# A change to a kernel

A Trainium2 kernel in raw Bass. Each change is traced through the code before it is run; then its result is given, and at the end why.

## The inputs

From the reference program:

~~~python
D_MODEL = 2048
BATCH = 1
SEQ = 256
DEPTH = 1
HEAD_DIM = 128
N_HEADS = D_MODEL // HEAD_DIM
MOBA_HEADS = N_HEADS // 2
NSA_HEADS = N_HEADS - MOBA_HEADS
NSA_KV_GROUPS = 2
NSA_REP = NSA_HEADS // NSA_KV_GROUPS
MOBA_WIDTH = MOBA_HEADS * HEAD_DIM
NSA_WIDTH = NSA_HEADS * HEAD_DIM
NSA_KV_WIDTH = NSA_KV_GROUPS * HEAD_DIM
NSA_N_GATES = 3 * NSA_HEADS
IN_COLS = 4 * MOBA_WIDTH + 2 * NSA_WIDTH + 6 * NSA_KV_WIDTH + NSA_N_GATES
MOBA_BLOCK = 256
MOBA_TOPK = 3
MOBA_Q_CHUNK = 32
CMP_BLOCK = 32
CMP_STRIDE = 16
CMP_HIDDEN = 2 * HEAD_DIM
SEL_BLOCK = 64
SEL_TOPK = 8
WINDOW = 512
NSA_Q_CHUNK = 64
ROPE_THETA = 10000.0
EPS = 1e-6
kernel_name = 'hybrid_moba_nsa_layer'
_drawn_inputs = setup_inputs
def setup_inputs(seed: int = 0) -> dict:
    key = jax.random.key(seed)
    ks = jax.random.split(key, 13)
    f32 = jnp.float32
    def nrm(k, shape, fan_in):
        return jax.random.normal(k, shape, f32) * (fan_in ** -0.5)
    x = jax.random.normal(ks[0], (BATCH, SEQ, D_MODEL), f32)
    positions = jnp.broadcast_to(jnp.arange(SEQ, dtype=jnp.int32)[None, :], (BATCH, SEQ))
    w_in = nrm(ks[1], (DEPTH, D_MODEL, IN_COLS), D_MODEL)
    g_norm = 1.0 + 0.01 * jax.random.normal(ks[2], (DEPTH, D_MODEL), f32)
    pe_ck = 0.1 * jax.random.normal(ks[3], (DEPTH, CMP_BLOCK, HEAD_DIM), f32)
    pe_cv = 0.1 * jax.random.normal(ks[4], (DEPTH, CMP_BLOCK, HEAD_DIM), f32)
    w_ck1 = nrm(ks[5], (DEPTH, CMP_BLOCK * HEAD_DIM, CMP_HIDDEN), CMP_BLOCK * HEAD_DIM)
    w_ck2 = nrm(ks[6], (DEPTH, CMP_HIDDEN, HEAD_DIM), CMP_HIDDEN)
    w_cv1 = nrm(ks[7], (DEPTH, CMP_BLOCK * HEAD_DIM, CMP_HIDDEN), CMP_BLOCK * HEAD_DIM)
    w_cv2 = nrm(ks[8], (DEPTH, CMP_HIDDEN, HEAD_DIM), CMP_HIDDEN)
    g_out_moba = 1.0 + 0.01 * jax.random.normal(ks[9], (DEPTH, MOBA_WIDTH), f32)
    g_out_nsa = 1.0 + 0.01 * jax.random.normal(ks[10], (DEPTH, NSA_WIDTH), f32)
    w_out = nrm(ks[11], (DEPTH, D_MODEL, D_MODEL), D_MODEL)
    g_final = 1.0 + 0.01 * jax.random.normal(ks[12], (D_MODEL,), f32)
    return {'x': x, 'positions': positions, 'w_in': w_in, 'g_norm': g_norm,
            'pe_ck': pe_ck, 'pe_cv': pe_cv, 'w_ck1': w_ck1, 'w_ck2': w_ck2,
            'w_cv1': w_cv1, 'w_cv2': w_cv2, 'g_out_moba': g_out_moba,
            'g_out_nsa': g_out_nsa, 'w_out': w_out, 'g_final': g_final}
def setup_inputs(seed=0):
    import zlib
    import numpy as np
    out = dict(_drawn_inputs(seed))
    spreads = {}
    factors = {'g_norm': 4.292,
     'pe_ck': 7.078,
     'g_out_moba': 64.0,
     'g_out_nsa': 64.0,
     'g_final': 33.851,
     'pe_cv': 7.803}
    for name, (base, spread) in spreads.items():
        noise = np.random.default_rng([zlib.crc32(name.encode()), seed]).standard_normal(out[name].shape)
        drawn = base * np.exp(spread * noise) if base else spread * noise
        out[name] = jnp.asarray(drawn.astype(out[name].dtype))
    for name, factor in factors.items():
        out[name] = (out[name] * factor).astype(out[name].dtype)
    return out
~~~

## The kernel

This version passes the check below. Parts that the changes do not touch are left out, as marked.

~~~python
import concourse.bass as bass
from concourse import mybir
from contextlib import ExitStack
S, D, P, HD = 256, 2048, 128, 128
MT = S // P
KT = D // P
NH = 8
HW = NH * HD
CW = 512
UK = 4
UPC = KT // UK
HPC = CW // HD
NG, NGATE = 2, 24
NCMP, CL, CS, CH = 15, 32, 16, 256
SCALE = HD ** -0.5
EPS = 1e-6
NEG = -3.0e38
FLOOR = -1.0e38
HALF = HD // 2
# ... lines 20 to 29 left out
NPROJ = NC * UPC
OUT_UNITS = [(0, 0), (0, 1), (1, 0), (1, 1), (0, 2), (1, 2), (0, 3), (1, 3)] + [(c, g) for c in (2, 3) for g in range(4)]
NSLOT = NPROJ + len(OUT_UNITS)
OUT_DONE = [NPROJ + max(i for i, u in enumerate(OUT_UNITS) if u[0] == c) for c in range(3)]
OUT_SLOT = OUT_DONE[:2] + [OUT_DONE[2] + 2]
# ... lines 35 to 46 stand in the diff
KINDS = [c[0] for c in CHUNKS] + ["out"] * 4
ROPED = ("kv", "nq", "mq", "mk")
def act_reads(i):
    return sum(ACT_READS[k] for k in KINDS[:i + 1])
# ... lines 51 to 55 left out
def transpose_rounds():
    out = {}
    for i, (kind, _, n) in enumerate(CHUNKS):
        s = UPC * i + UPC
        if kind == "kc":
            out[s], out[s + 1] = ("kc", 0, i), ("kc", 1, i)
        elif kind == "kv":
            out[s] = ("kv", n, i)
        elif kind == "nq":
            for k, m in ((0, 0), (0, 1), (1, 0), (1, 1)):
                out[s + 2 * k + m] = (("raw", "rot")[k], (n, m), i)
        elif kind in ("mq", "mk"):
            out[s], out[s + 1] = (kind, (n, 0), i), (kind, (n, 1), i)
# ... lines 69 to 75 stand in the diff
JOBS = [(20 + 2 * h + b, "nsa", h, b) for h in range(8) for b in range(2)] + \
       [(36 + h, "moba", h, 0) for h in range(4)] + [(42 + h, "moba", 4 + h, 0) for h in range(4)]
JOB_AT = {j[0]: n for n, j in enumerate(JOBS)}
LAST_JOB_SLOT = JOBS[-1][0]
# ... lines 80 to 102 left out
def build_layer(nc, x, positions, inv_freq, w_in, g_norm, pe_ck, pe_cv, w_ck1, w_ck2, w_cv1, w_cv2,
                g_out_moba, g_out_nsa, w_out, g_final, out):
    F32, F32R, BF16, I32 = mybir.dt.float32, mybir.dt.float32r, mybir.dt.bfloat16, mybir.dt.int32
    ALU, ACT = mybir.AluOpType, mybir.ActivationFunctionType
    with ExitStack() as ctx:
        def sb(name, shape, dt=F32):
            return ctx.enter_context(nc.sbuf_tensor(name, shape, dt))
        def sem(name):
            return ctx.enter_context(nc.semaphore(name))
        xo = sb("xo", [P, MT, D])
        xT_hi, xT_lo = sb("xT_hi", [P, KT, S], F32R), sb("xT_lo", [P, KT, S], F32R)
# ... lines 114 to 130 left out
        crows, grows = pT[:, 1, 0:P], pT[0:16, 1, P:2 * P]
# ... lines 132 to 139 left out
        ccols = sb("ccols", [P, 96])
        invf, pos_i, pos_f = sb("invf", [P, HALF]), sb("pos_i", [P, MT], I32), sb("pos_f", [P, MT])
# ... lines 142 to 151 left out
        kcT, vpad = sb("kcT", [P, TP]), sb("vpad", [P, HPC, HD])
        ssy, rstdy = sb("ssy", [P, 2, MT, 2]), sb("rstdy", [P, 2, MT])
        ssf, ssf1, rstdf = sb("ssf", [P, MT, 4]), sb("ssf1", [P, MT]), sb("rstdf", [P, MT])
        def bank(name):
# ... lines 156 to 162 stand in the diff
        raw_in = [sem(f"raw_in{i}") for i in range(RAW)]
        ck_in = [sem(f"ck_in{i}") for i in range(2)]
        grow_in, crow_in, trig_in, wg_in, w2_in = sem("grow_in"), sem("crow_in"), sem("trig_in"), sem("wg_in"), sem("w2_in")
        acc_in, gfin_in, out_in = sem("acc_in"), sem("gfin_in"), sem("out_in")
        ident_ok, consts_ok, pool_step = sem("ident_ok"), sem("consts_ok"), sem("pool_step")
# ... lines 168 to 173 stand in the diff
        crows_T, x_round, unit_used, t_round = sem("crows_T"), sem("x_round"), sem("unit_used"), sem("t_round")
        ck_used, ck_sum, ck2_done = sem("ck_used"), sem("ck_sum"), sem("ck2_done")
        gates_done, gates_sum, last_done = sem("gates_done"), sem("gates_sum"), sem("last_done")
        scores_done, pt_done, pv_done, y_round = sem("scores_done"), sem("pt_done"), sem("pv_done"), sem("y_round")
        hi_ready, xhi_done, sq_done, trig_act = sem("hi_ready"), sem("xhi_done"), sem("sq_done"), sem("trig_act")
        act_read, ck_exp, ck2_out, gate_exp = sem("act_read"), sem("ck_exp"), sem("ck2_out"), sem("gate_exp")
        first_hi, quarters_ok, exp_done, pt_out, y_sq = sem("first_hi"), sem("quarters_ok"), sem("exp_done"), sem("pt_out"), sem("y_sq")
        yhi_done, fin_sq, fin_act = sem("yhi_done"), sem("fin_sq"), sem("fin_act")
        cols_ok, xg_done, lo_ready, dve_read = sem("cols_ok"), sem("xg_done"), sem("lo_ready"), sem("dve_read")
        dve_step, trig_arg, tables_ok = sem("dve_step"), sem("trig_arg"), sem("tables_ok")
        hid_ready, first_lo, gates_ok, xlo_odd = sem("hid_ready"), sem("first_lo"), sem("gates_ok"), sem("xlo_odd")
        s_read, negmax_ok, prob_ready, o_out = sem("s_read"), sem("negmax_ok"), sem("prob_ready"), sem("o_out")
        y_scaled, yg_done, ylo_done, ssf_ok, fin_dve = sem("y_scaled"), sem("yg_done"), sem("ylo_done"), sem("ssf_ok"), sem("fin_dve")
        t_out = sem("t_out")
        block = ctx.enter_context(nc.Block())
        def x_buf(r):
            q, m = r // 2, r % 2
            return Q[:, q * UK:(q + 1) * UK, m * P:(m + 1) * P]
        def unit_src(u):
            if u < NPROJ:
                col, g = CHUNKS[u // UPC][1], u % UPC
                src = w_in[0, g * UK * P:(g + 1) * UK * P, col:col + CW]
            else:
                c, g = OUT_UNITS[u - NPROJ]
                src = w_out[0, g * UK * P:(g + 1) * UK * P, c * CW:(c + 1) * CW]
            return src.rearrange("(k p) c -> p k c", p=P)
        def split_of(u):
            if u == NSLOT - 1:
                return [t[:, NH:KT, :].rearrange("p a t -> p (a t)").rearrange("p (k c) -> p k c", k=UK) for t in (xT_hi, xT_lo)]
            return w_hi[:, u % SPL], w_lo[:, u % SPL]
        @block.sync
        def _(sp):
            def x_quarter(q):
                sp.dma_start(xo[:, :, q * CW:(q + 1) * CW],
                             x[0, :, q * CW:(q + 1) * CW].rearrange("(m p) c -> p m c", p=P)).then_inc(x_in[q], 16)
            def unit(u):
                if u < 2 * FIRST:
                    sp.wait_ge(first_lo, UK * (u - RAW + 1))
                else:
                    sp.wait_ge(lo_ready, u - RAW - FIRST + 1)
                sp.dma_start(w_raw[:, u % RAW], unit_src(u)).then_inc(raw_in[u % RAW], 16)
            def first_unit(u, ks=range(UK)):
                for k in ks:
                    sp.dma_start(w_raw[:, u, k, :], unit_src(u)[:, k, :]).then_inc(first_in[u * UK + k], 16)
# ... lines 218 to 224 stand in the diff
                l0 = (c % 4) * 8
# ... lines 226 to 238 stand in the diff
                if u == RAW:
                    with nc.allow_non_contiguous_dma(reason="24 gate columns"):
                        sp.dma_start(wg[:, :, :], w_in[0, :, COL_G:COL_G + 32].rearrange("(k p) c -> p k c", p=P)).then_inc(wg_in, 16)
                if u == RAW + 1:
                    for n, w in enumerate((w_ck2, w_cv2)):
                        sp.dma_start(w2[:, n, :, :], w[0].rearrange("(t p) d -> p t d", p=P)).then_inc(w2_in, 16)
# ... lines 245 to 247 left out
                if u == 54:
                    sp.wait_ge(scores_done, len(JOBS))
                    sp.dma_start(acc, x[0].rearrange("(m p) c -> p m c", p=P)).then_inc(acc_in, 16)
                if u == 56:
                    sp.dma_start(g_fin, g_final.rearrange("(a d) -> a d", a=1).to_broadcast([P, D])).then_inc(gfin_in, 16)
            for m in range(MT):
                for h, done in enumerate((fin_act, fin_dve)):
                    sp.wait_ge(done, m + 1)
                    sp.dma_start(out[0, m * P:(m + 1) * P, h * HW:(h + 1) * HW], acc[:, m, h * HW:(h + 1) * HW]).then_inc(out_in, 16)
            sp.wait_ge(out_in, 32 * MT)
        @block.gpsimd
        def _(pool):
# ... lines 260 to 267 left out
            nc.gpsimd.memset(pT[:, 1, 0:P], 0.0).then_inc(crow_pad, 1)
# ... lines 269 to 271 left out
                nc.gpsimd.affine_select(out=mask[:, c0:c0 + P], in_=mask[:, c0:c0 + P], compare_op=ALU.is_ge, fill=NEG,
                                        base=0, pattern=[[-1, P]], channel_multiplier=1).then_inc(consts_ok, 1)
            link(nc.gpsimd.memset(sel[:, :], 0.0))
            for n in range(4):
# ... lines 276 to 287 stand in the diff
            pool.wait_ge(rstd_ok, 1)
            nc.gpsimd.tensor_scalar(nrstd[:, :], rstd[:, :], -1.0, None, ALU.mult).then_inc(rstd_ok, 1)
            for i, kind in enumerate(KINDS[:NC]):
# ... lines 291 to 304 left out
                elif kind == "z":
# ... lines 306 to 309 left out
                    for m in range(MT):
                        pool.wait_ge(dve_read, dve_reads(i - 1) + m + 1)
                        nc.gpsimd.tensor_tensor(xo[:, m, n * CW:(n + 1) * CW], xo[:, m, n * CW:(n + 1) * CW],
                                                z[:, m, :], ALU.mult).then_inc(y_done, 1)
                    if n % 2:
# ... lines 315 to 317 left out
                        link(nc.gpsimd.tensor_scalar(rstdy[:, h, :], rstdy[:, h, :], 1.0 / HW, EPS, ALU.mult, ALU.add))
                        nc.gpsimd.tensor_tensor(rstdy[:, h, :], rstdy[:, h, :], half_c[:, :], ALU.pow).then_inc(rstdy_ok, 1)
            pool.wait_ge(gfin_in, 16)
            for c in range(3):
                for m in range(MT):
                    pool.wait_ge(fin_sq, 2 * c + m + 1)
                    nc.gpsimd.tensor_tensor(acc[:, m, c * CW:(c + 1) * CW], acc[:, m, c * CW:(c + 1) * CW],
                                            g_fin[:, c * CW:(c + 1) * CW], ALU.mult).then_inc(gmul, 1)
            pool.wait_ge(ssf_ok, 2)
            for m in range(MT):
                pool.wait_ge(fin_sq, 7 + m)
                one = slice(m, m + 1)
                link(nc.gpsimd.tensor_scalar(ssf1[:, one], ssf[:, m, 3:4], 1.0 / D, ssf1[:, one], ALU.mult, ALU.add))
                nc.gpsimd.tensor_tensor(rstdf[:, one], ssf1[:, one], half_c[:, one], ALU.pow).then_inc(rstdf_ok, 1)
        @block.tensor
        def _(pe):
            def transpose4(bank_, srcs, done):
                for n, src in enumerate(srcs):
                    last = nc.tensor.transpose(bank_[:, n * P:(n + 1) * P], src, ident[:, :])
                last.then_inc(done, 1)
# ... lines 338 to 355 stand in the diff
                return nc.tensor.matmul(dst, a_lo, b_hi, start=False, stop=last)
            def operands(u, m, k):
                if u < NPROJ:
                    c, row, sh, sl = u // UPC, (u % UPC) * UK + k, xT_hi, xT_lo
                else:
                    c, g = OUT_UNITS[u - NPROJ]
                    row, sh, sl = (g * UK + k, ymT_hi, ymT_lo) if g < 2 else ((g - 2) * UK + k, xT_hi, xT_lo)
                    c += NC
                tok = slice(m * P, (m + 1) * P)
                wh, wl = split_of(u)
                return proj_b[c % 2][m][:, :], sh[:, row, tok], sl[:, row, tok], wh[:, k, :], wl[:, k, :]
            def bank_free(c):
                if c >= 2:
                    pe.wait_ge(act_read, act_reads(c - 2))
                    pe.wait_ge(dve_read, dve_reads(c - 2))
# ... lines 371 to 390 stand in the diff
                if m == 0 and k == 0 and u == FIRST:
                    pe.wait_ge(lo_ready, 1)
# ... lines 393 to 401 stand in the diff
                if u < UPC:
                    return first_unit(u)
                if u < NPROJ:
                    c, g = u // UPC, u % UPC
                else:
                    c, g = OUT_UNITS[u - NPROJ]
                    c += NC
# ... lines 409 to 414 stand in the diff
                        last = three_products(*operands(u, m, k), g == 0 and k == 0, g == UPC - 1 and k == UK - 1)
                last.then_inc(unit_used, 1)
            def last_chunk():
                bank_free(NC + 3)
                for m in range(MT):
                    for g in range(UPC):
                        if m == 0:
                            pe.wait_ge(lo_ready, LAST + g - FIRST + 1)
                        for k in range(UK):
                            last = three_products(*operands(LAST + g, m, k), g == 0 and k == 0, g == UPC - 1 and k == UK - 1)
                    last.then_inc(last_done, 1)
            def round_(slot):
# ... lines 427 to 434 left out
                else:
                    pe.wait_ge(cols_ok, 2)
                if kind == "kc":
                    pe.wait_ge(act_read, act_reads(i - 1) + which + 1)
                    srcs = [raw_e[:, which, h * HD:(h + 1) * HD] for h in range(HPC)]
                elif kind == "kv":
                    pe.wait_ge(rope_sum, rope_sums(i))
                    srcs = [rope_a[:, m, g * HD:(g + 1) * HD] for g in range(NG) for m in range(MT)]
                elif kind == "raw":
                    pe.wait_ge(act_read, act_reads(i))
                    srcs = [raw_e[:, which[1], h * HD:(h + 1) * HD] for h in range(HPC)]
                else:
                    pe.wait_ge(rope_sum, rope_sums(i - 1) + which[1] + 1)
                    srcs = [rope_a[:, which[1], h * HD:(h + 1) * HD] for h in range(HPC)]
                transpose4(b_t, srcs, t_round)
# ... lines 450 to 486 left out
            def gates():
                pe.wait_ge(wg_in, 16)
                pe.wait_ge(ck2_out, 1)
                pe.wait_ge(xg_done, x_steps(7))
# ... lines 491 to 543 left out
            def values(j):
# ... lines 545 to 556 left out
                for m in range(MT):
# ... lines 558 to 568 left out
                    for n, (a, v) in enumerate(prods):
                        last = nc.tensor.matmul(b_o[:, m * P:(m + 1) * P], a, v, start=n == 0, stop=n == len(prods) - 1)
                last.then_inc(pv_done, 1)
            def y_round_(r):
                half, hg, m = r
                n = Y_NO[r]
                if half == 0:
# ... lines 576 to 578 left out
                    bank_ = b_t
                    if n:
                        pe.wait_ge(yg_done, n)
                else:
                    pe.wait_ge(y_scaled, 2 + m + 1)
                    bank_ = (b_t, b_s, b_p, b_o)[n - 4]
                    if n == 4:
                        pe.wait_ge(yg_done, 4)
                transpose4(bank_, [xo[:, m, half * HW + (hg * HPC + h) * HD:half * HW + (hg * HPC + h + 1) * HD]
                                   for h in range(HPC)], y_round)
            def keep_busy(n):
                for _ in range(n):
                    nc.tensor.matmul(proj_b[1][1][:, 0:P], ident[:, :], ident[:, :], start=True, stop=True)
            pe.wait_ge(ident_ok, 1)
            keep_busy(6)
# ... lines 594 to 606 stand in the diff
                for c in range(8):
                    if CK_SLOT[c] == slot:
                        ck_unit(c)
                if slot in CK_SUM_SLOT:
# ... lines 611 to 629 left out
                for r in Y_ROUNDS.get(slot, []):
# ... lines 631 to 633 left out
        def _(act):
            def hi(u):
                act.wait_ge(raw_in[u % RAW], 16 * (u // RAW))
                act.wait_ge(unit_used, u - SPL + 1 if u < NSLOT - 1 else NPROJ)
                nc.scalar.activation(split_of(u)[0], w_raw[:, u % RAW], ACT.Copy).then_inc(hi_ready, 1)
            def first_hi_(u, ks):
# ... lines 640 to 650 stand in the diff
                if i == 0:
                    act.wait_ge(rstd_ok, 1)
                if kind == "nq" and n:
                    act.wait_ge(t_round, rounds_by(UPC * i + UPC - 1))
                for m in range(MT):
                    b = proj_b[i % 2][m]
                    if kind in ("kv", "nq"):
                        act.wait_ge(dve_read, dve_reads(i - 1) + 2 * (m + 1))
                    if kind in ("kc", "nq"):
                        nc.scalar.activation(raw_e[:, m, :], b[:, :], ACT.Copy, scale=rstd[:, m:m + 1]).then_inc(act_read, 1)
                    elif kind == "kv":
                        nc.scalar.activation(nv[:, n, m, :], b[:, 2 * HD:4 * HD], ACT.Copy, scale=rstd[:, m:m + 1]).then_inc(act_read, 1)
                    elif kind == "mv":
                        nc.scalar.activation(mv[:, m, n * CW:(n + 1) * CW], b[:, :], ACT.Copy, scale=rstd[:, m:m + 1]).then_inc(act_read, 1)
                    elif kind == "z":
# ... lines 666 to 670 left out
                        nc.scalar.activation(z[:, m, :], b[:, :], ACT.Sigmoid, scale=rstd[:, m:m + 1]).then_inc(act_read, 1)
            def round_out(slot):
# ... lines 673 to 676 left out
                if kind == "kv":
                    dst = Q[:, Q_KS + 2 * which:Q_KS + 2 * which + 2, :]
                    src = b_t[:, :].rearrange("p (g t) -> p g t", g=NG)
                else:
# ... lines 681 to 683 left out
                    src = b_t[:, :].rearrange("p (h t) -> p h t", h=HPC)
                nc.scalar.activation(dst, src, ACT.Copy).then_inc(t_out, 1)
            def exps(j):
                act.wait_ge(negmax_ok, j + 1)
                b = j % 2
                for n, (c0, c1) in enumerate(((0, P), (P, 3 * P))):
                    last = nc.scalar.activation(prob[:, b, c0:c1], prob[:, b, c0:c1], ACT.Exp, bias=nmx[:, b, n:n + 1],
                                                scale=SCALE, accum_out=sums[:, b, n:n + 1])
                last.then_inc(exp_done, 1)
            def prob_out(j):
                act.wait_ge(pt_done, j + 1)
                nc.scalar.activation(pT[:, j % 2, 0:3 * P], b_p[:, 0:3 * P], ACT.Copy).then_inc(pt_out, 1)
            def cmp_scores_out(n):
# ... lines 697 to 699 left out
                nc.scalar.activation(scT, cmp_banks[n][:, 0:S].rearrange("p (m t) -> p m t", m=MT), ACT.Copy).then_inc(cs_out, 1)
            def cmp_exp(n):
                act.wait_ge(pc_shift, n + 1)
                nc.scalar.activation(pc, pc, ACT.Exp, scale=SCALE).then_inc(pc_exp, 1)
            def cmp_out(n):
# ... lines 705 to 707 left out
                nc.scalar.activation(pcT, cmp_banks[n][:, 0:S].rearrange("p (m t) -> p m t", m=MT), ACT.Copy).then_inc(pcT_out, 1)
            def quarters_out(n):
                act.wait_ge(*((ck_used, 4), (gates_done, 1), (ck_used, 8))[n])
                act.wait_ge(*((cols_ok, 2), (ck_sum, 1), (gates_sum, 1))[n])
                src = (b_s[:, 0:CH], b_o[:, 0:S], b_s[:, CH:2 * CH])[n]
                nc.scalar.activation(quarters, src, ACT.Copy).then_inc(quarters_ok, 1)
            def hidden_exp(kv):
                act.wait_ge(ck_sum, kv + 1)
                nc.scalar.activation(hid_e[:, :, :], b_p[:, 2 * kv * TP:2 * (kv + 1) * TP].rearrange("p (a n) -> p a n", a=2),
                                     ACT.Exp, scale=-1.0).then_inc(ck_exp, 1)
            def ck2_evac(kv):
                act.wait_ge(ck2_done, kv + 1)
                if kv == 0:
                    nc.scalar.activation(kcT[:, :], b_o[:, 0:TP], ACT.Copy).then_inc(ck2_out, 1)
                else:
                    act.wait_ge(pad_ok, 1)
                    for j in range(HPC):
                        rows = slice(32 * j, 32 * j + 32)
                        last = nc.scalar.activation(vpad[rows, j, :], b_o[rows, HD:2 * HD], ACT.Copy)
# ... lines 727 to 734 left out
            def y_hi(r):
                half, hg, m = r
                dst = (ymT_hi, xT_hi)[half]
                act.wait_ge(yg_done, Y_NO[r] + 1)
                nc.scalar.activation(dst[:, hg * HPC:(hg + 1) * HPC, m * P:(m + 1) * P],
                                     pT[:, Y_NO[r] % 2, :].rearrange("p (h t) -> p h t", h=HPC), ACT.Copy).then_inc(yhi_done, 1)
            def final_squares(c, m):
                act.wait_ge(dve_read, dve_reads(NC + c - 1) + m + 1)
                act.wait_ge(*((fin_sq, 2 * c + m) if c + m else (y_sq, 8)))
# ... lines 744 to 764 stand in the diff
                if slot == 0:
                    x_hi(4)
                    x_hi(5)
                    first_hi_(2, range(UK))
                elif slot + 2 < NSLOT:
                    hi(slot + 2)
# ... lines 771 to 776 stand in the diff
                    for m in range(MT):
                        if m:
                            act.wait_ge(sq_done, m)
                        nc.scalar.activation(junk, xo[:, m, :], ACT.Square, accum_out=ssx[:, m:m + 1]).then_inc(sq_done, 1)
# ... lines 781 to 790 left out
                if slot % UPC == UPC - 1 and slot < NPROJ and ACT_READS[KINDS[slot // UPC]]:
                    evac(slot // UPC)
# ... lines 793 to 804 left out
                if slot == GATE_SLOT + 1:
                    act.wait_ge(gates_sum, 1)
                    for m in range(MT):
                        nc.scalar.activation(gate[:, m, :], b_o[:, 384 + m * 32:384 + m * 32 + NGATE], ACT.Exp,
                                             scale=nrstd[:, m:m + 1]).then_inc(gate_exp, 1)
                if slot in (49, 52, 56, 60):
                    y_squares((49, 52, 56, 60).index(slot))
                for r in Y_ROUNDS.get(slot, []):
# ... lines 813 to 817 left out
            for m in range(MT):
                final_squares(3, m)
                act.wait_ge(rstdf_ok, m + 1)
                nc.scalar.activation(acc[:, m, 0:HW], acc[:, m, 0:HW], ACT.Copy, scale=rstdf[:, m:m + 1]).then_inc(fin_act, 1)
        @block.vector
        def _(dve):
# ... lines 824 to 828 left out
            def lo(u):
                dve.wait_ge(hi_ready, u - FIRST + 1)
                wh, wl = split_of(u)
                nc.vector.tensor_tensor(wl, w_raw[:, u % RAW], wh.bitcast(F32), ALU.subtract).then_inc(lo_ready, 1)
            def first_lo_(u, ks):
                for k in ks:
# ... lines 835 to 846 stand in the diff
                nc.vector.tensor_tensor(xT_lo[:, q * UK:(q + 1) * UK, m * P:(m + 1) * P],
                                        x_buf(r),
                                        xT_hi[:, q * UK:(q + 1) * UK, m * P:(m + 1) * P].bitcast(F32),
                                        ALU.subtract).then_inc(xlo_odd, 1)
            def angles():
                dve.wait_ge(trig_in, 32)
                link(nc.vector.tensor_copy(pos_f[:, :], pos_i[:, :]))
                ang, n, r, c = (trig[:, i, :] for i in range(4))
                for m in range(MT):
                    link(nc.vector.tensor_scalar(trig[:, 0, m * HALF:(m + 1) * HALF], invf[:, :], pos_f[:, m:m + 1], None, ALU.mult))
                link(nc.vector.tensor_scalar(n, ang, INV_2PI, MAGIC, ALU.mult, ALU.add))
                link(nc.vector.tensor_scalar(n, n, MAGIC, None, ALU.subtract))
                link(nc.vector.scalar_tensor_tensor(r, n, -C1, ang, ALU.mult, ALU.add))
                link(nc.vector.scalar_tensor_tensor(r, n, -C2, r, ALU.mult, ALU.add))
                link(nc.vector.scalar_tensor_tensor(r, n, -C3, r, ALU.mult, ALU.add))
                link(nc.vector.tensor_scalar(r, r, PI, -PI, ALU.min, ALU.max))
                link(nc.vector.scalar_tensor_tensor(c, r, -1.0, r, ALU.mult, ALU.max))
                nc.vector.tensor_scalar(c, c, -1.0, 1.5707963267948966, ALU.mult, ALU.add).then_inc(trig_arg, 2)
            def tables():
                dve.wait_ge(trig_act, 2)
                dve.wait_ge(rstd_ok, 1)
                for m in range(MT):
                    sn, cs = trig[:, 2, m * HALF:(m + 1) * HALF], trig[:, 3, m * HALF:(m + 1) * HALF]
                    nc.vector.tensor_scalar(rope_c[:, m, 0:HALF], cs, rstd[:, m:m + 1], None, ALU.mult).then_inc(tables_ok, 1)
                    nc.vector.tensor_scalar(rope_c[:, m, HALF:HD], cs, rstd[:, m:m + 1], None, ALU.mult).then_inc(tables_ok, 1)
                    nc.vector.tensor_scalar(rope_s[:, m, 0:HALF], sn, rstd[:, m:m + 1], -1.0, ALU.mult, ALU.mult).then_inc(tables_ok, 1)
                    nc.vector.tensor_scalar(rope_s[:, m, HALF:HD], sn, rstd[:, m:m + 1], None, ALU.mult).then_inc(tables_ok, 1)
            def rope(i):
                kind = KINDS[i]
                nh = NG if kind == "kv" else HPC
                dve.wait_ge(unit_used, UPC * (i + 1))
                dve.wait_ge(t_round, rounds_by(UPC * i + UPC - 1))
                dve.wait_ge(rope_sum, rope_sums(i - 1))
                dve.wait_ge(tables_ok, 8)
                for m in range(MT):
                    b = proj_b[i % 2][m][:, 0:nh * HD]
# ... lines 883 to 885 left out
                    nc.vector.tensor_tensor(rope_a[:, m, 0:nh * HD].rearrange("p (h d) -> p h d", h=nh), heads, cosb,
                                            ALU.mult).then_inc(dve_read, 1)
                    sinb = rope_s[:, m, :].rearrange("p (a d) -> p a d", a=2).unsqueeze(1).to_broadcast([P, nh, 2, HALF])
                    nc.vector.tensor_tensor(rope_b[:, m, 0:nh * HD].rearrange("p (h a d) -> p h a d", h=nh, a=2),
                                            halves[:, :, ::-1, :], sinb, ALU.mult).then_inc(dve_read, 1)
            def kc_out(slot):
                _, m, _ = ROUNDS[slot]
                dve.wait_ge(t_round, ROUND_NO[slot] + 1)
                for kv in range(2):
                    src = b_t[:, kv * 2 * P:(kv + 1) * 2 * P].rearrange("p (a l) -> p a l", l=CS)
# ... lines 896 to 901 left out
            def hidden(kv):
# ... lines 903 to 905 left out
                nc.vector.tensor_tensor(hidT[:, kv, :, :], b_p[:, 2 * kv * TP:2 * (kv + 1) * TP].rearrange("p (a n) -> p a n", a=2),
                                        hid_e[:, :, :], ALU.mult).then_inc(hid_ready, 1)
# ... lines 908 to 911 left out
            def cmp_shift(n):
# ... lines 913 to 919 left out
                nc.vector.tensor_tensor(pc, pc,
                                        mxc[:, :, :].unsqueeze(3).to_broadcast([P, MT, HPC, TP]), ALU.subtract).then_inc(pc_shift, 1)
            def cmp_norm(n):
# ... lines 923 to 927 left out
                nc.vector.tensor_tensor(pc, pc,
                                        sumc[:, :, :].unsqueeze(3).to_broadcast([P, MT, HPC, TP]), ALU.mult).then_inc(pc_ready, 1)
            def row_max(j):
# ... lines 931 to 933 left out
                for n, (c0, c1) in enumerate(((0, P), (P, 3 * P))):
                    nc.vector.tensor_tensor_reduce(out=prob[:, j % 2, c0:c1], in0=b_s[:, c0:c1], in1=mask[:, c0:c1],
                                                   scale=1.0, scalar=NEG, op0=ALU.add, op1=ALU.max,
                                                   accum_out=mx[:, j % 2, n:n + 1]).then_inc(s_read, 1)
                dve.wait_ge(s_read, score_reads(j))
                nc.vector.tensor_scalar(nmx[:, j % 2, :], mx[:, j % 2, :], FLOOR, -SCALE,
                                        ALU.max, ALU.mult).then_inc(negmax_ok, 1)
# ... lines 941 to 951 left out
            def o_evac(j):
# ... lines 953 to 955 left out
                nc.vector.tensor_copy(xo[:, :, col:col + HD], b_o[:, 0:2 * P].rearrange("p (m d) -> p m d", m=MT)).then_inc(o_out, 1)
            def silu(i):
                n = CHUNKS[i][2]
                z = (rope_a, rope_b)[n % 2]
                for m in range(MT):
                    dve.wait_ge(act_read, act_reads(i - 1) + m + 1)
                    nc.vector.scalar_tensor_tensor(z[:, m, :], proj_b[i % 2][m][:, :], rstd[:, m:m + 1], z[:, m, :],
                                                   ALU.mult, ALU.mult).then_inc(dve_read, 1)
            def y_scale(half):
                dve.wait_ge(rstdy_ok, half + 1)
                for m in range(MT):
                    y = xo[:, m, half * HW:(half + 1) * HW]
                    nc.vector.tensor_scalar(y, y, rstdy[:, half, m:m + 1], None, ALU.mult).then_inc(y_scaled, 1)
            def y_parts(r):
                half, hg, m = r
                n = Y_NO[r]
                bank_ = b_t if half == 0 else (b_t, b_s, b_p, b_o)[n - 4]
                dve.wait_ge(y_round, n + 1)
                dve.wait_ge(pt_out, len(JOBS))
                g0 = 16 + half * NH + hg * HPC
                yg = pT[:, n % 2, :].rearrange("p (h t) -> p h t", h=HPC)
                nc.vector.tensor_tensor(yg, bank_[:, :].rearrange("p (h t) -> p h t", h=HPC),
                                        ccols[:, g0:g0 + HPC].unsqueeze(2).to_broadcast([P, HPC, P]), ALU.mult).then_inc(yg_done, 1)
                dve.wait_ge(yhi_done, n + 1)
                hi_, lo_ = ((ymT_hi, ymT_lo), (xT_hi, xT_lo))[half]
                sl = (slice(None), slice(hg * HPC, (hg + 1) * HPC), slice(m * P, (m + 1) * P))
                nc.vector.tensor_tensor(lo_[sl], yg, hi_[sl].bitcast(F32), ALU.subtract).then_inc(ylo_done, 1)
            def residual(c, m):
# ... lines 984 to 990 left out
                nc.vector.tensor_tensor(a, proj_b[(NC + c) % 2][m][:, :], a, ALU.add).then_inc(dve_read, 1)
            def row_sum(m):
                dve.wait_ge(fin_sq, 5 + m)
                link(nc.vector.tensor_reduce(ssf1[:, m:m + 1], ssf[:, m, 0:3], mybir.AxisListType.X, ALU.add))
                nc.vector.tensor_scalar(ssf1[:, m:m + 1], ssf1[:, m:m + 1], 1.0 / D, EPS, ALU.mult, ALU.add).then_inc(ssf_ok, 1)
            def final(m):
                dve.wait_ge(rstdf_ok, m + 1)
                r = rstdf[:, m:m + 1]
                nc.vector.tensor_scalar(acc[:, m, 2 * CW:3 * CW], acc[:, m, 2 * CW:3 * CW], r, None, ALU.mult)
                a = acc[:, m, 3 * CW:4 * CW]
                nc.vector.scalar_tensor_tensor(a, a, r, g_fin[:, 3 * CW:4 * CW], ALU.mult, ALU.mult).then_inc(fin_dve, 1)
# ... lines 1002 to 1013 stand in the diff
            first_lo_(1, [0])
            x_lo(3)
            first_lo_(1, [1, 2])
            for slot in range(NSLOT):
                if slot == 0:
                    x_g(4)
                    x_g(5)
                    first_lo_(1, [3])
                    first_lo_(2, [0])
                    x_lo(5)
                    first_lo_(2, [1, 2, 3])
                elif slot == 1:
                    x_g(6)
                    x_g(7)
                    lo(3)
                    x_lo(7)
                elif slot + 2 < NSLOT:
                    lo(slot + 2)
                if slot == 2:
                    dve.wait_ge(crows_T, 2)
                    nc.vector.tensor_copy(ccols[:, KT:], b_s[:, 0:80]).then_inc(cols_ok, 1)
                    dve.wait_ge(cols_ok, 2)
# ... lines 1036 to 1046 left out
                if slot % UPC == UPC - 1 and slot < NPROJ:
                    if KINDS[slot // UPC] in ROPED:
                        rope(slot // UPC)
                    if KINDS[slot // UPC] == "z":
                        silu(slot // UPC)
# ... lines 1052 to 1074 left out
def kernel(**inputs):
# ... lines 1076 to 1080 left out
    inv_freq = _np.ascontiguousarray(_np.broadcast_to(freq.astype(_np.float32), (P, HALF)))
# ... lines 1082 to 1091 left out
~~~

## The check

Each version is built for the chip and then run in the instruction-level simulator with its race detector on. The run must end, and the outputs must be finite and agree with the reference within bounds. A version can fail by a data race, a semaphore race, a deadlock, NaN or inf, wrong values, a read of memory that it has not written, or a refusal by the build. The simulator fills memory that was never written with NaN and refuses most reads of bytes that still belong to an earlier tile. The race detector takes semaphore waits and drains, with what follows from them, as order. Queue order serves between TensorE's matmuls and transposes, except in the row-tile case below; on another engine it does not order a compute instruction's write after an earlier compute instruction's read, whatever the distance. It also counts as data races, when nothing orders them, two engines on one PSUM bank and 32-partition quadrant, reads included; two matmuls from different row tiles of one tiling mode into one bank and quadrant; and two Pool instructions in which different Q7 cores both read or both write the same 16 partitions, the cores being counted from each operand's start partition. A wait on an engine's compute instruction covers its earlier compute instructions. Most reads of SBUF or PSUM bytes last written under another tensor's name are refused, padding included.

## Change 1, to the kernel above

~~~diff
--- before.py
+++ after.py
@@ -35,12 +35,12 @@
 RAW, SPL = 3, 3
 FIRST = 3
 HH, LH, HL = 0, 1, 2
-ORDER_0 = [(HH, 0, 0), (LH, 0, 0), (HL, 0, 0), (HH, 0, 1), (LH, 0, 1), (HH, 1, 0), (HH, 1, 1), (HL, 1, 0), (HH, 0, 2), (LH, 0, 2),
-           (LH, 1, 0), (LH, 1, 1), (HL, 0, 1), (HL, 1, 1), (HH, 1, 2), (LH, 1, 2), (HH, 0, 3), (LH, 0, 3), (HH, 1, 3), (LH, 1, 3),
-           (HL, 0, 2), (HL, 1, 2), (HL, 0, 3), (HL, 1, 3)]
+ORDER_0 = [(HH, 0, 0), (LH, 0, 0), (HH, 0, 1), (LH, 0, 1), (HL, 0, 0), (HL, 0, 1), (HH, 1, 0), (HL, 1, 0), (HH, 1, 1), (HL, 1, 1),
+           (LH, 1, 0), (LH, 1, 1), (HH, 0, 2), (LH, 0, 2), (HH, 1, 2), (HL, 0, 2), (LH, 1, 2), (HL, 1, 2), (HH, 0, 3), (LH, 0, 3),
+           (HH, 1, 3), (LH, 1, 3), (HL, 0, 3), (HL, 1, 3)]
 ORDER_N = [(HH, m, k) for m in range(MT) for k in range(UK)] + [(LH, m, k) for m in range(MT) for k in range(UK)] + \
           [(HL, m, k) for k in range(UK) for m in range(MT)]
-X_ROUNDS_AT = {(0, 12): 2, (1, 8): 4, (2, 8): 6}
+X_ROUNDS_AT = {(0, 3): [1], (0, 15): [2, 3], (1, 8): [4, 5], (2, 8): [6, 7]}
 LAST = NSLOT - UPC
 ACT_READS = {"kc": 2, "kv": 2, "nq": 2, "mq": 0, "mk": 0, "mv": 2, "z": 2, "out": 0}
 DVE_READS = {"kc": 0, "kv": 4, "nq": 4, "mq": 4, "mk": 4, "mv": 0, "z": 2, "out": 2}
@@ -69,7 +69,9 @@
     return out
 ROUNDS = transpose_rounds()
 def x_steps(r):
-    return r + 2
+    return r - 1
+def x_rounds(r):
+    return r + 3
 ROUND_NO = {s: n for n, s in enumerate(sorted(ROUNDS))}
 def rounds_by(slot):
     return sum(s <= slot for s in ROUNDS)
@@ -156,7 +158,7 @@
             return ctx.enter_context(nc.psum_tensor(name, [P, 512], F32))
         proj_b = [[bank(f"proj{i}{m}") for m in range(MT)] for i in range(2)]
         b_s, b_o, b_t, b_p = bank("b_s"), bank("b_o"), bank("b_t"), bank("b_p")
-        xbanks = [b_s, b_o, b_t, b_p]
+        half_banks = [[b_s, proj_b[1][0]], [b_o, proj_b[1][1]]]
         cmp_banks = [b_p, b_t]
         x_in = [sem(f"x_in{q}") for q in range(5)]
         first_in = [sem(f"first_in{n}") for n in range(FIRST * UK)]
@@ -168,6 +170,7 @@
         sel_ok, xlo_even, rstd_ok, rope_sum, y_done = sem("sel_ok"), sem("xlo_even"), sem("rstd_ok"), sem("rope_sum"), sem("y_done")
         rstdy_ok, rstdf_ok = sem("rstdy_ok"), sem("rstdf_ok")
         crow_pad = sem("crow_pad")
+        x0_hi, x0_lo, x1_hi, x1_lo, xg_early = sem("x0_hi"), sem("x0_lo"), sem("x1_hi"), sem("x1_lo"), sem("xg_early")
         gmul, pad_ok, cmask_ok = sem("gmul"), sem("pad_ok"), sem("cmask_ok")
         cs_done, cs_out, ct_done, cs_read, pc_shift, pc_exp, pc_ready = sem("cs_done"), sem("cs_out"), sem("ct_done"), sem("cs_read"), sem("pc_shift"), sem("pc_exp"), sem("pc_ready")
         pcT_done, pcT_out = sem("pcT_done"), sem("pcT_out")
@@ -218,7 +221,7 @@
             def ck_unit(c):
                 if c == 0:
                     sp.wait_ge(sq_done, 2)
-                    sp.wait_ge(x_round, x_steps(7))
+                    sp.wait_ge(x_round, x_rounds(7))
                 if c >= 2:
                     sp.wait_ge(ck_used, c - 1)
                 w = (w_ck1, w_cv1)[c // 4]
@@ -226,13 +229,20 @@
                 sp.dma_start(xo[:, c % 2, :].rearrange("p (l h) -> p l h", l=8),
                              w[0, l0 * HD:(l0 + 8) * HD, :].rearrange("(l d) h -> d l h", d=HD)).then_inc(ck_in[c % 2], 16)
             sp.dma_start(xo[:, 0, 0:CW], x[0, 0:P, 0:CW]).then_inc(x_in[0], 16)
-            first_unit(0, [0])
+            first_unit(0, [0, 1])
             sp.dma_start(xo[:, 1, 0:CW], x[0, P:2 * P, 0:CW]).then_inc(x_in[4], 16)
-            first_unit(0, [1, 2, 3])
+            first_unit(0, [2, 3])
             x_quarter(1)
             for u in range(1, FIRST):
                 first_unit(u)
                 x_quarter(u + 1)
+            sp.wait_ge(crow_pad, 1)
+            for r0, src in ((0, g_out_moba[0].rearrange("(k p) -> k p", p=P)), (8, g_out_nsa[0].rearrange("(k p) -> k p", p=P)),
+                            (16, pe_ck[0]), (48, pe_cv[0])):
+                sp.dma_start(crows[r0:r0 + src.shape[0], :], src).then_inc(crow_in, 16)
+            with nc.allow_non_contiguous_dma(reason="256 positions"):
+                sp.dma_start(pos_i[:, :], positions[0].rearrange("(m p) -> p m", p=P)).then_inc(trig_in, 16)
+            sp.dma_start(invf[:, :], inv_freq).then_inc(trig_in, 16)
             ck_next = 0
             for u in range(RAW, NSLOT):
                 unit(u)
@@ -276,12 +286,11 @@
                 link(nc.gpsimd.affine_select(out=sel[:, :], in_=sel[:, :], compare_op=ALU.not_equal, fill=1.0, base=-32 * n,
                                              pattern=[[-1, 32]], channel_multiplier=1))
             nc.gpsimd.memset(KV8[:, D:], 0.0).then_inc(sel_ok, 1)
-            for r, k0, k1 in ((0, 0, 2), (0, 2, 4), (2, 0, 4), (4, 0, 4), (6, 0, 4)):
-                q, m = r // 2, r % 2
-                pool.wait_ge(xhi_done, x_steps(r) - (k1 == 2))
-                ks, tok = slice(q * UK + k0, q * UK + k1), slice(m * P, (m + 1) * P)
-                nc.gpsimd.tensor_tensor(xT_lo[:, ks, tok], x_buf(r)[:, k0:k1, :], xT_hi[:, ks, tok].bitcast(F32),
-                                        ALU.subtract).then_inc(xlo_even, 1)
+            for r in (2, 4, 6):
+                q = r // 2
+                pool.wait_ge(xhi_done, x_steps(r))
+                ks = slice(q * UK, (q + 1) * UK)
+                nc.gpsimd.tensor_tensor(xT_lo[:, ks, 0:P], x_buf(r), xT_hi[:, ks, 0:P].bitcast(F32), ALU.subtract).then_inc(xlo_even, 1)
             pool.wait_ge(sq_done, 2)
             link(nc.gpsimd.tensor_scalar(ssx[:, :], ssx[:, :], 1.0 / D, EPS, ALU.mult, ALU.add))
             nc.gpsimd.tensor_tensor(rstd[:, :], ssx[:, :], half_c[:, :], ALU.pow).then_inc(rstd_ok, 1)
@@ -338,18 +347,16 @@
             def x_round_(r):
                 q, m = r // 2, r % 2
                 pe.wait_ge(x_in[4 * m if q == 0 else q], 16)
-                if r == 2:
-                    pe.wait_ge(xg_done, x_steps(0))
                 if r == 3:
                     pe.wait_ge(cols_ok, 1)
                 if r >= 4:
-                    pe.wait_ge(xg_done, x_steps(r - 4))
+                    pe.wait_ge(xg_done, x_steps(r - 2))
                 srcs = [xo[:, m, (q * UK + k) * P:(q * UK + k + 1) * P] for k in range(UK)]
-                if r == 0:
-                    transpose4(b_s[:, 0:2 * P], srcs[0:2], x_round)
-                    transpose4(b_t[:, 0:2 * P], srcs[2:4], x_round)
-                else:
-                    transpose4(xbanks[r % 4], srcs, x_round)
+                if r < 2:
+                    transpose4(half_banks[r][0][:, 0:2 * P], srcs[0:2], x_round)
+                    transpose4(half_banks[r][1][:, 0:2 * P], srcs[2:4], x_round)
+                else:
+                    transpose4((b_t, b_p)[r % 2], srcs, x_round)
             def three_products(dst, a_hi, a_lo, b_hi, b_lo, first, last):
                 nc.tensor.matmul(dst, a_hi, b_hi, start=first, stop=False)
                 nc.tensor.matmul(dst, a_hi, b_lo, start=False, stop=False)
@@ -371,20 +378,20 @@
             def first_product(u, kind, m, k):
                 dst, x_hi, x_lo, w_hi_, w_lo_ = operands(u, m, k)
                 if kind == HH:
-                    if k == 0:
-                        pe.wait_ge(xhi_done, x_steps(2 * u + m) - (u == 0 and m == 0))
-                    if u == 0 and m == 0 and k == 2:
-                        pe.wait_ge(xhi_done, x_steps(0))
+                    if u == 0:
+                        pe.wait_ge(*((x1_hi, k + 1) if m else (x0_hi, k // 2 + 1)))
+                    elif k == 0:
+                        pe.wait_ge(xhi_done, x_steps(2 * u + m))
                     if m == 0 and u < FIRST:
                         pe.wait_ge(first_hi, u * UK + k + 1)
                     if m == 0 and k == 0 and u == FIRST:
                         pe.wait_ge(hi_ready, 1)
                     return nc.tensor.matmul(dst, x_hi, w_hi_, start=u == 0 and k == 0, stop=False)
                 if kind == LH:
-                    if k == 0:
-                        pe.wait_ge((xlo_even, xlo_odd)[m], u + 1 + (u > 0 and m == 0))
-                    if u == 0 and m == 0 and k == 2:
-                        pe.wait_ge(xlo_even, 2)
+                    if u == 0:
+                        pe.wait_ge((x0_lo, x1_lo)[m], k + 1)
+                    elif k == 0:
+                        pe.wait_ge((xlo_even, xlo_odd)[m], u)
                     return nc.tensor.matmul(dst, x_lo, w_hi_, start=False, stop=False)
                 if m == 0 and u < FIRST:
                     pe.wait_ge(first_lo, u * UK + k + 1)
@@ -393,9 +400,8 @@
                 return nc.tensor.matmul(dst, x_hi, w_lo_, start=False, stop=u == UPC - 1 and k == UK - 1)
             def first_unit(u):
                 for n, (kind, m, k) in enumerate(ORDER_0 if u == 0 else ORDER_N):
-                    if (u, n) in X_ROUNDS_AT:
-                        x_round_(X_ROUNDS_AT[u, n])
-                        x_round_(X_ROUNDS_AT[u, n] + 1)
+                    for r in X_ROUNDS_AT.get((u, n), []):
+                        x_round_(r)
                     last = first_product(u, kind, m, k)
                 last.then_inc(unit_used, 1)
             def unit(u):
@@ -409,6 +415,8 @@
                     pe.wait_ge(ylo_done, 4 if g < 2 else 2 * g + 2)
                 if g == 0:
                     bank_free(c)
+                if u == UPC:
+                    pe.wait_ge(xg_early, 2 * UK)
                 pe.wait_ge(lo_ready, u - FIRST + 1)
                 for m in range(MT):
                     for k in range(UK):
@@ -594,13 +602,12 @@
             pe.wait_ge(grow_in, 16)
             nc.tensor.transpose(b_p[:, 0:KT], grows, ident[0:KT, 0:KT]).then_inc(crows_T, 1)
             x_round_(0)
-            keep_busy(3)
-            x_round_(1)
+            keep_busy(2)
             for slot in range(LAST):
                 unit(slot)
                 if slot == 2:
                     pe.wait_ge(crow_in, 64)
-                    pe.wait_ge(xg_done, x_steps(4))
+                    pe.wait_ge(xg_early, 2 * UK)
                     nc.tensor.transpose(b_s[:, 0:P], crows, ident[:, :]).then_inc(crows_T, 1)
                 if slot in ROUNDS:
                     round_(slot)
@@ -640,11 +647,21 @@
                 for k in ks:
                     act.wait_ge(first_in[u * UK + k], 16)
                     nc.scalar.activation(w_hi[:, u, k, :], w_raw[:, u, k, :], ACT.Copy).then_inc(first_hi, 1)
-            def x_hi(r, k0=0, k1=UK):
+            def x_hi(r):
                 q, m = r // 2, r % 2
-                act.wait_ge(xg_done, x_steps(r) - (k1 < UK))
-                nc.scalar.activation(xT_hi[:, q * UK + k0:q * UK + k1, m * P:(m + 1) * P],
-                                     x_buf(r)[:, k0:k1, :], ACT.Copy).then_inc(xhi_done, 1)
+                act.wait_ge(xg_done, x_steps(r))
+                nc.scalar.activation(xT_hi[:, q * UK:(q + 1) * UK, m * P:(m + 1) * P], x_buf(r), ACT.Copy).then_inc(xhi_done, 1)
+            def early_src(r, k):
+                return half_banks[r][k // 2][:, k % 2 * P:(k % 2 + 1) * P]
+            def x1_hi_(half):
+                act.wait_ge(x_round, 3 + half)
+                act.wait_ge(cols_ok, 1)
+                for k in (2 * half, 2 * half + 1):
+                    nc.scalar.activation(xT_hi[:, k, P:S], early_src(1, k), ACT.Copy, scale=ccols[:, k:k + 1]).then_inc(x1_hi, 1)
+            def early_x_g(r):
+                act.wait_ge((x0_lo, x1_lo)[r], UK)
+                for k in range(UK):
+                    nc.scalar.activation(x_buf(r)[:, k, :], early_src(r, k), ACT.Copy, scale=ccols[:, k:k + 1]).then_inc(xg_early, 1)
             def evac(i):
                 kind, _, n = CHUNKS[i]
                 act.wait_ge(unit_used, UPC * (i + 1))
@@ -744,21 +761,13 @@
                 nc.scalar.activation(junk[:, 0:CW], acc[:, m, c * CW:(c + 1) * CW], ACT.Square,
                                      accum_out=ssf[:, m, c:c + 1]).then_inc(fin_sq, 1)
             act.dma_start(grows, g_norm[0].rearrange("(k p) -> k p", p=P)).then_inc(grow_in, 16)
-            x_hi(0, 0, 2)
-            x_hi(0, 2, 4)
             first_hi_(0, [0, 1])
-            x_hi(1)
-            first_hi_(0, [2, 3])
-            act.wait_ge(crow_pad, 1)
-            for r0, src in ((0, g_out_moba[0].rearrange("(k p) -> k p", p=P)), (8, g_out_nsa[0].rearrange("(k p) -> k p", p=P)),
-                            (16, pe_ck[0]), (48, pe_cv[0])):
-                act.dma_start(crows[r0:r0 + src.shape[0], :], src).then_inc(crow_in, 16)
-            with nc.allow_non_contiguous_dma(reason="256 positions"):
-                act.dma_start(pos_i[:, :], positions[0].rearrange("(m p) -> p m", p=P)).then_inc(trig_in, 16)
-            act.dma_start(invf[:, :], inv_freq).then_inc(trig_in, 16)
-            first_hi_(1, [0])
+            x1_hi_(0)
+            first_hi_(0, [2])
+            x1_hi_(1)
+            first_hi_(0, [3])
             x_hi(2)
-            first_hi_(1, [1])
+            first_hi_(1, [0, 1])
             x_hi(3)
             first_hi_(1, [2, 3])
             for slot in range(NSLOT):
@@ -771,6 +780,8 @@
                 if slot == 1:
                     x_hi(6)
                     x_hi(7)
+                    early_x_g(0)
+                    early_x_g(1)
                 if slot == 2:
                     for q in range(5):
                         act.wait_ge(x_in[q], 16)
@@ -835,12 +846,26 @@
                     dve.wait_ge(first_hi, u * UK + k + 1)
                     nc.vector.tensor_tensor(w_lo[:, u, k, :], w_raw[:, u, k, :], w_hi[:, u, k, :].bitcast(F32),
                                             ALU.subtract).then_inc(first_lo, 1)
-            def x_g(r, k0=0, k1=UK):
+            def x_g(r):
                 q, m = r // 2, r % 2
-                dve.wait_ge(x_round, x_steps(r) - (k1 < UK))
-                g = ccols[:, q * UK + k0:q * UK + k1].unsqueeze(2).to_broadcast([P, k1 - k0, P])
-                src = (b_t[:, 0:2 * P] if k0 else xbanks[r % 4][:, 0:(k1 - k0) * P]).rearrange("p (k t) -> p k t", k=k1 - k0)
-                nc.vector.tensor_tensor(x_buf(r)[:, k0:k1, :], src, g, ALU.mult).then_inc(xg_done, 1)
+                dve.wait_ge(x_round, x_rounds(r))
+                g = ccols[:, q * UK:(q + 1) * UK].unsqueeze(2).to_broadcast([P, UK, P])
+                nc.vector.tensor_tensor(x_buf(r), (b_t, b_p)[m][:, :].rearrange("p (k t) -> p k t", k=UK), g, ALU.mult).then_inc(xg_done, 1)
+            def x0_hi_(half):
+                dve.wait_ge(x_round, half + 1)
+                ks = slice(2 * half, 2 * half + 2)
+                nc.vector.tensor_tensor(xT_hi[:, ks, 0:P], half_banks[0][half][:, 0:2 * P].rearrange("p (k t) -> p k t", k=2),
+                                        ccols[:, ks].unsqueeze(2).to_broadcast([P, 2, P]), ALU.mult).then_inc(x0_hi, 1)
+            def x0_lo_(ks):
+                for k in ks:
+                    dve.wait_ge(x0_hi, k // 2 + 1)
+                    nc.vector.scalar_tensor_tensor(xT_lo[:, k, 0:P], half_banks[0][k // 2][:, k % 2 * P:(k % 2 + 1) * P], ccols[:, k:k + 1],
+                                                   xT_hi[:, k, 0:P].bitcast(F32), ALU.mult, ALU.subtract).then_inc(x0_lo, 1)
+            def x1_lo_(ks):
+                for k in ks:
+                    dve.wait_ge(x1_hi, 2 * (k // 2) + 2)
+                    nc.vector.scalar_tensor_tensor(xT_lo[:, k, P:S], half_banks[1][k // 2][:, k % 2 * P:(k % 2 + 1) * P], ccols[:, k:k + 1],
+                                                   xT_hi[:, k, P:S].bitcast(F32), ALU.mult, ALU.subtract).then_inc(x1_lo, 1)
             def x_lo(r):
                 q, m = r // 2, r % 2
                 dve.wait_ge(xhi_done, x_steps(r))
@@ -1002,12 +1027,14 @@
             dve.wait_ge(crows_T, 1)
             nc.vector.tensor_copy(ccols[:, 0:KT], b_p[:, 0:KT]).then_inc(cols_ok, 1)
             dve.wait_ge(cols_ok, 1)
-            x_g(0, 0, 2)
-            x_g(0, 2, 4)
-            first_lo_(0, [0])
-            x_g(1)
-            x_lo(1)
-            first_lo_(0, [1, 2])
+            x0_hi_(0)
+            x0_lo_([0, 1])
+            first_lo_(0, [0, 1])
+            x0_hi_(1)
+            x1_lo_([0, 1])
+            x0_lo_([2, 3])
+            first_lo_(0, [2])
+            x1_lo_([2, 3])
             x_g(2)
             x_g(3)
             first_lo_(0, [3])
~~~

### Trace

1. Hunks in order.
 - `ORDER_0`, `X_ROUNDS_AT`: order of the 24 products of unit 0; where x rounds 1 to 7 run on PE.
 - `x_steps(r)` becomes r-1; `x_rounds(r)` = r+3 is added.
 - `half_banks`: b_s, proj10, b_o, proj11 replace `xbanks`.
 - Five new semaphores: x0_hi, x0_lo, x1_hi, x1_lo, xg_early.
 - SP: `ck_unit` wait changed, first DMAs reordered, crows/pos/invf DMAs moved here from ACT.
 - Pool: low parts for rounds 2, 4, 6 only.
 - PE: banks and waits of x rounds, waits of `first_product`, waits on xg_early at u == 4 and at slot 2, `keep_busy(2)`.
 - ACT: `x1_hi_`, `early_x_g`, new prologue, early_x_g in slot 1.
 - DVE: `x_g` on b_t/b_p, `x0_hi_`, `x0_lo_`, `x1_lo_`, new prologue.

2. Counts. Rounds 0 and 1 each call `transpose4` twice, giving x_round 2 and 4; round 2 gives 5, round 7 gives 10. `x_rounds(2)` = 5 and `x_rounds(7)` = 10 agree, and SP's ck wait of 10 is met only at round 7. `x_g` runs for r = 2..7, so xg_done is r-1; `x_hi` runs 2..7 in the same order, so xhi_done is r-1. xlo_even gets 3 (Pool, r = 2, 4, 6) and xlo_odd 3 (x_lo 3, 5, 7); the LH wait is u for u = 1, 2, 3. These agree.

3. Is `ORDER_0` complete, and does each product's data precede it? It holds 8 HH, 8 LH and 8 HL. HH(0,0) and HH(1,0), the two with `start`, come first in proj00 and proj01. m = 1 products skip the weight waits: LH 1,k follows HH 0,k for every k; HL 1,0 and 1,1 follow HL 0,0 and 0,1; HL 1,2 follows HL 0,2; HL 1,3 is last. HL m,k always follows HH m,k, which waits for x hi. Nothing reads early.

4. Does the prologue deadlock?
 - PE: round 0, then HH00 (x0_hi 1, first_hi 1), LH00 (x0_lo 1), HH01 (first_hi 2), round 1 before index 3.
 - DVE: x0_hi_(0) at x_round 1, x0_lo 0 and 1, first_lo 0 and 1 (first_hi 2 from ACT's first line), x0_hi_(1) at x_round 2, then x1_lo 0 and 1 needing x1_hi 2.
 - ACT's x1_hi_(0) needs x_round 3, given by round 1, which needs x0_hi 1, x0_lo 1, first_hi 2 and x_in[4] 16. The chain closes.
 - PE goes on: HL00 and HL01 (first_lo 2), HH10, HH11 (x1_hi 2), LH10, LH11 (x1_lo 2), HH02 (first_hi 3, after x1_hi_(0)), LH02 (x0_lo 3, DVE after x1_lo 1), HH12 (x1_hi 3, x_round 4 already given), rounds 2 and 3 at index 15, HL02 (first_lo 3), LH12 (x1_lo 3).
 - The DVE waits in `x_g(2)` for x_round 5 only after x1_lo 4, and PE reaches round 2 without needing first_lo 4. HL03 needs first_lo 4, after x_g(3), at x_round 6.
 No cycle.

5. Middle slots. Rounds 4 and 5 run at unit 1 index 8, needing xg_done 1 and 2. Unit 1 HH needs xhi_done 1 and 2 and first_hi up to 8; ACT's prologue supplies all. DVE slot 0 waits for x_round 7 and 8 and then gives first_lo 8, which only HL of unit 1 needs. Unit 2 needs xhi_done 3 and 4, from ACT slot 0; rounds 6 and 7 wait for xg_done 3 and 4. ACT slot 1 does `hi(3)` (unit_used 1, raw_in[0] 16), x_hi 6 and 7, then early_x_g, whose waits x0_lo 4 and x1_lo 4 were met in the prologue. PE reaches the xg_early wait of 8 after unit 2, and ACT needs nothing later than round 7. It ends.

6. Do DVE and ACT meet in one PSUM bank? The Trainium skill's PSUM page counts two engines' reads of one bank and quadrant as a collision. b_s and proj10: DVE reads in x0_hi and x0_lo; ACT reads only in early_x_g(0) after x0_lo 4, which covers all of them. b_o: ACT reads k = 0, 1, and DVE's x1_lo waits `2 * (k // 2) + 2` = 2. proj11: ACT reads k = 2, 3, and DVE waits for 4. For k = 0 the wait is 2, not 1, so DVE does not enter b_o during ACT's second read. early_x_g(1) follows x1_lo 4. Closed for all four.

7. Does PE write a bank that is still read? x_round 1 is raised after PE's writes to b_s, and the next transposes go to proj10, another bank. `keep_busy(2)` writes proj11, then round 1 overwrites it on the same queue; nobody reads it before x_round 4. b_s next takes the crows transpose, after xg_early 8. proj10/11 are next written at u = 4, after the same count. b_o is next written after slot 2's wait as far as the printed lines show. b_t: rounds 4 and 6 wait for xg_done 1 and 3; b_p: round 3 waits for cols_ok 1, rounds 5 and 7 for xg_done 2 and 4. Last reads of b_t and b_p (x_g 6, 7) are covered by unit 3's xhi_done 5 and 6.

8. Is x_buf(0), x_buf(1) read before ACT writes it? Both are now late. Pool's r = 0 and `x_lo(1)` reads are gone. The gates wait for xg_done 6 and follow PE's xg_early 8 at slot 2, if the gate slot is later; GATE_SLOT's value is left out, but w2/wg arrive from unit 3's DMA on and `gates` waits for ck2_out, so it is. Later writes to the x_buf part of Q come after the gates through unchanged waits.

9. Moved DMAs. SP waits for crow_pad 1 before crows, so the Pool memset is ordered; Pool's memset needs nothing from SP's later DMAs in the printed lines. crow_in reaches 4*16 = 64 and trig_in 32, waited for in full. `unit(3)` then waits for first_lo 4, and no producer of it needs a later SP DMA.

10. Operand legality and self-order. x0_lo takes PSUM in0, SBUF scalar, SBUF in1: one PSUM tensor input. The value is x*g - hi, the right low part, written to F32R as before. DVE's reads of its own xT_hi wait on x0_hi k//2+1. ACT's scale reads of ccols follow its cols_ok 1 wait. x0_hi writes F32R from DVE where ACT Copy did before; DVE already writes F32R in w_lo, and any rounding remainder falls into lo.

11. Forecast. The riskiest access is the shared reading of b_o and proj11 by ACT and DVE, closed by `dve.wait_ge(x1_hi, 2 * (k // 2) + 2)` and `act.wait_ge((x0_lo, x1_lo)[r], UK)`. The reuse of proj10/11 by chunk 1 is closed by `pe.wait_ge(xg_early, 2 * UK)`. No fault is found; a pass is expected, with some doubt left to unprinted lines.

Verdict before the run: it passes the check (chance of passing: 87 in 100).

### Result

The version passed the check. It also gave the right result on a Trainium2 chip.

## Why change 1 passed

A near version failed with a data race:

~~~text
PsumBankConflict: PSUM bank conflict (core 0): DVE READ(b_o) and the earlier Activation READ(b_o) both use PSUM bank 5, partitions 0-31, and nothing orders them: the earlier instruction is Activation instruction #8 and engine DVE is only synchronized with Activation instructions through #4.
Prior Instruction I-3132 : ACT Activation out=[dt.float32r@xT_hi_set+896:[[4096, 128], [1, 128]]] in=[dt.float32@b_o_set+384:[[512, 128], [1, 128]], 0, dt.float32@ccols_set+3:[[96, 128], [1, 1]], 0] func=ActivationFunctionType.Copy  update:S[x1_hi]++1
[cut]
~~~

From that version to this one (the hunks that bear on the fault; 3 others are left out):

~~~diff
--- before.py
+++ after.py
@@ -157,6 +159,5 @@
         proj_b = [[bank(f"proj{i}{m}") for m in range(MT)] for i in range(2)]
         b_s, b_o, b_t, b_p = bank("b_s"), bank("b_o"), bank("b_t"), bank("b_p")
-        x_banks = [b_s, b_o, b_t, b_p, proj_b[1][1], b_t, b_p, proj_b[1][1]]
-        x0_banks = [b_s, proj_b[1][0]]
+        half_banks = [[b_s, proj_b[1][0]], [b_o, proj_b[1][1]]]
         cmp_banks = [b_p, b_t]
         x_in = [sem(f"x_in{q}") for q in range(5)]
@@ -349,12 +350,12 @@
                 if r == 3:
                     pe.wait_ge(cols_ok, 1)
-                if r >= 5:
-                    pe.wait_ge(xg_done, x_steps(r - 3))
+                if r >= 4:
+                    pe.wait_ge(xg_done, x_steps(r - 2))
                 srcs = [xo[:, m, (q * UK + k) * P:(q * UK + k + 1) * P] for k in range(UK)]
-                if r == 0:
-                    transpose4(x0_banks[0][:, 0:2 * P], srcs[0:2], x_round)
-                    transpose4(x0_banks[1][:, 0:2 * P], srcs[2:4], x_round)
-                else:
-                    transpose4(x_banks[r], srcs, x_round)
+                if r < 2:
+                    transpose4(half_banks[r][0][:, 0:2 * P], srcs[0:2], x_round)
+                    transpose4(half_banks[r][1][:, 0:2 * P], srcs[2:4], x_round)
+                else:
+                    transpose4((b_t, b_p)[r % 2], srcs, x_round)
             def three_products(dst, a_hi, a_lo, b_hi, b_lo, first, last):
                 nc.tensor.matmul(dst, a_hi, b_hi, start=first, stop=False)
@@ -651,14 +652,15 @@
                 act.wait_ge(xg_done, x_steps(r))
                 nc.scalar.activation(xT_hi[:, q * UK:(q + 1) * UK, m * P:(m + 1) * P], x_buf(r), ACT.Copy).then_inc(xhi_done, 1)
-            def x1_hi_(ks):
-                act.wait_ge(x_round, 3)
+            def early_src(r, k):
+                return half_banks[r][k // 2][:, k % 2 * P:(k % 2 + 1) * P]
+            def x1_hi_(half):
+                act.wait_ge(x_round, 3 + half)
                 act.wait_ge(cols_ok, 1)
-                for k in ks:
-                    nc.scalar.activation(xT_hi[:, k, P:S], b_o[:, k * P:(k + 1) * P], ACT.Copy, scale=ccols[:, k:k + 1]).then_inc(x1_hi, 1)
+                for k in (2 * half, 2 * half + 1):
+                    nc.scalar.activation(xT_hi[:, k, P:S], early_src(1, k), ACT.Copy, scale=ccols[:, k:k + 1]).then_inc(x1_hi, 1)
             def early_x_g(r):
-                act.wait_ge(x_round, 2 + r)
+                act.wait_ge((x0_lo, x1_lo)[r], UK)
                 for k in range(UK):
-                    b = b_o[:, k * P:(k + 1) * P] if r else x0_banks[k // 2][:, k % 2 * P:(k % 2 + 1) * P]
-                    nc.scalar.activation(x_buf(r)[:, k, :], b, ACT.Copy, scale=ccols[:, k:k + 1]).then_inc(xg_early, 1)
+                    nc.scalar.activation(x_buf(r)[:, k, :], early_src(r, k), ACT.Copy, scale=ccols[:, k:k + 1]).then_inc(xg_early, 1)
             def evac(i):
                 kind, _, n = CHUNKS[i]
@@ -761,7 +763,7 @@
             act.dma_start(grows, g_norm[0].rearrange("(k p) -> k p", p=P)).then_inc(grow_in, 16)
             first_hi_(0, [0, 1])
-            x1_hi_([0, 1])
+            x1_hi_(0)
             first_hi_(0, [2])
-            x1_hi_([2, 3])
+            x1_hi_(1)
             first_hi_(0, [3])
             x_hi(2)
@@ -847,21 +849,21 @@
             def x_g(r):
                 q, m = r // 2, r % 2
-                dve.wait_ge(x_round, r + 2)
+                dve.wait_ge(x_round, x_rounds(r))
                 g = ccols[:, q * UK:(q + 1) * UK].unsqueeze(2).to_broadcast([P, UK, P])
-                nc.vector.tensor_tensor(x_buf(r), x_banks[r][:, :].rearrange("p (k t) -> p k t", k=UK), g, ALU.mult).then_inc(xg_done, 1)
+                nc.vector.tensor_tensor(x_buf(r), (b_t, b_p)[m][:, :].rearrange("p (k t) -> p k t", k=UK), g, ALU.mult).then_inc(xg_done, 1)
             def x0_hi_(half):
                 dve.wait_ge(x_round, half + 1)
                 ks = slice(2 * half, 2 * half + 2)
-                nc.vector.tensor_tensor(xT_hi[:, ks, 0:P], x0_banks[half][:, 0:2 * P].rearrange("p (k t) -> p k t", k=2),
+                nc.vector.tensor_tensor(xT_hi[:, ks, 0:P], half_banks[0][half][:, 0:2 * P].rearrange("p (k t) -> p k t", k=2),
                                         ccols[:, ks].unsqueeze(2).to_broadcast([P, 2, P]), ALU.mult).then_inc(x0_hi, 1)
             def x0_lo_(ks):
                 for k in ks:
                     dve.wait_ge(x0_hi, k // 2 + 1)
-                    nc.vector.scalar_tensor_tensor(xT_lo[:, k, 0:P], x0_banks[k // 2][:, k % 2 * P:(k % 2 + 1) * P], ccols[:, k:k + 1],
+                    nc.vector.scalar_tensor_tensor(xT_lo[:, k, 0:P], half_banks[0][k // 2][:, k % 2 * P:(k % 2 + 1) * P], ccols[:, k:k + 1],
                                                    xT_hi[:, k, 0:P].bitcast(F32), ALU.mult, ALU.subtract).then_inc(x0_lo, 1)
             def x1_lo_(ks):
                 for k in ks:
-                    dve.wait_ge(x1_hi, k + 1)
-                    nc.vector.scalar_tensor_tensor(xT_lo[:, k, P:S], b_o[:, k * P:(k + 1) * P], ccols[:, k:k + 1],
+                    dve.wait_ge(x1_hi, 2 * (k // 2) + 2)
+                    nc.vector.scalar_tensor_tensor(xT_lo[:, k, P:S], half_banks[1][k // 2][:, k % 2 * P:(k % 2 + 1) * P], ccols[:, k:k + 1],
                                                    xT_hi[:, k, P:S].bitcast(F32), ALU.mult, ALU.subtract).then_inc(x1_lo, 1)
             def x_lo(r):
~~~

The weakest place is round 1's result, which two engines read out of the same PSUM banks: ACT in `x1_hi_` and DVE in `x1_lo_`. The Trainium skill's PSUM page counts a ScalarE read against a VectorE read of one bank and quadrant as a collision, whatever the columns. The check uses the same rule.

The near version kept all four pieces in `b_o`, and `x1_lo_` waited only for `dve.wait_ge(x1_hi, k + 1)`. At k = 0 that covers one ACT read, while ACT goes on reading k = 1, 2 and 3. The message shows it: the earlier ACT read is `b_o_set+384` with `ccols_set+3`, so k = 3. It is instruction #8, and DVE is synchronized only through #4. The DVE read is not printed; k = 0 is likely.

Two changes close this. `half_banks` puts k = 0, 1 in `b_o` and k = 2, 3 in `proj_b[1][1]`. `dve.wait_ge(x1_hi, 2 * (k // 2) + 2)` waits for 2, then 4, so both ACT reads of a bank are complete. The longer wait without the split would leave reads k = 2, 3 of `b_o` open (not run).

ACT's second visit, `early_x_g`, waits for `(x0_lo, x1_lo)[r]` to reach `UK`, which follows every DVE read. Bank reuse at `u == UPC` waits for `xg_early` 8. The version also gave the right result on the chip.

The trace in hindsight. The forecast was right. Step 6 decided it: it applied the read-against-read rule and showed the waits of 2 and 4 against ACT's pairs of reads.

Step 5 has one false phrase: first_lo 8, "which only HL of unit 1 needs". SP's `unit(4)` also waits for it, since `UK * (u - RAW + 1)` is 8; DVE produces it without unit 4's DMA, so no cycle follows.

Step 8's claim that the gates come after the `xg_early` wait rests on the left-out `GATE_SLOT`. Step 7 on later writes of `b_o` and step 10 on the type of `w_lo` also lean on unprinted lines. The passes in the simulator and on the chip give no sign against them.

To carry over. When a change lets ACT and DVE both read a PSUM bank directly, check that every ACT read and every DVE read of one bank and 32-partition quadrant are ordered one way or the other, since a wait counted per column slice does not prevent a collision.
